# A change to a kernel

A Trainium2 kernel in raw Bass. Each change is traced through the code before it is run; then its result is given, and at the end why.

## The inputs

From the reference program:

~~~python
D_MODEL = 1024
BATCH = 1
SEQ = 256
DEPTH = 2
D_MIX = D_MODEL
HG_HEADS = 4
HG_DK = 128
HG_DV = 128
HG_W = HG_HEADS * HG_DV
HG_CHUNK = 64
NSA_HEADS = 8
NSA_KV_HEADS = 2
NSA_DH = 64
NSA_G = NSA_HEADS // NSA_KV_HEADS
NSA_W = NSA_HEADS * NSA_DH
KV_W = NSA_KV_HEADS * NSA_DH
CMP_BLOCK = 32
CMP_STRIDE = 16
CMP_HIDDEN = 128
SLC_BLOCK = 64
SLC_TOPK = 16
SLC_Q_BLOCK = 64
WINDOW = 512
Q_BLOCK = 128
FORCE_SCORE = 1e4
ROPE_THETA = 500000.0
ROPE_DIM = NSA_DH // 4
PLE_DIM = 256
RMS_EPS = 1e-6
IN_SPLITS = (HG_W,) * 5 + (NSA_W,) + (KV_W,) * 6 + (3 * NSA_HEADS, NSA_W)
IN_COLS = 5 * HG_W + NSA_W + 6 * KV_W + 3 * NSA_HEADS + NSA_W
N_EVEN = (DEPTH + 1) // 2
N_ODD = DEPTH // 2
LRU_WIDTH = D_MODEL // 2
LRU_HEADS = 8
LRU_HEAD_DIM = LRU_WIDTH // LRU_HEADS
LRU_CONV = 4
LRU_C = 8.0
LRU_MIN_RAD = 0.9
LRU_MAX_RAD = 0.999
SC_WIDTH = D_MODEL // 2
SC_CONV = 3
EVEN_IN = 2 * LRU_WIDTH + 3 * SC_WIDTH
SGU_WIDTH = D_MODEL // 2
SGU_HEADS = 8
CHUNK = 128
FOX_HEADS = 8
def setup_inputs(seed=0):
    out = dict(first_inputs(seed))
    for name, value in second_inputs(seed + 1).items():
        if name != "x":
            out[name + "_2"] = value
    return out
def setup_inputs(seed=0):
    import zlib
    import numpy as np
    out = dict(_drawn_inputs(seed))
    spreads = {}
    factors = {'hgrn_onorm_g': 4.602,
     'nsa_qnorm_g': 8.0,
     'nsa_knorm_g': 8.0,
     'cmp_pe': 4.902,
     'ple_norm_g': 5.378,
     'lru_ba_2': 8.0,
     'lru_bx_2': 5.257,
     'sgu_norm_2': 5.59,
     'fox_bf_2': 4.945,
     'sgu_b_2': 2.892}
    for name, (base, spread) in spreads.items():
        noise = np.random.default_rng([zlib.crc32(name.encode()), seed]).standard_normal(out[name].shape)
        drawn = base * np.exp(spread * noise) if base else spread * noise
        out[name] = __import__('jax').numpy.asarray(drawn.astype(out[name].dtype))
    for name, factor in factors.items():
        out[name] = (out[name] * factor).astype(out[name].dtype)
    return out
~~~

## The kernel

This version passes the check below. Parts that the changes do not touch are left out, as marked.

~~~python
from contextlib import ExitStack
import numpy as np
import concourse.bass as bass
from concourse import mybir
P = 128
T = 256
NT = T // P
D = 1024
ND = D // P
DEPTH = 2
HALF = 512
NH4 = HALF // P
IN1 = 4376
PLE = 256
FF = 2816
NFF = FF // P
# ... lines 17 to 111 left out
    def put(key, src, c0, n, split=True):
# ... lines 113 to 128 left out
LOADS, LOAD_NO, SPLIT_NO = panel_plan()
# ... lines 130 to 133 left out
SPLIT_KEYS = list(SPLIT_NO)
def build(nc, a, out):
    fills = {}
    bank_fills = [0] * 8
    with ExitStack() as ctx:
        def sb(name, cols, dt=F32):
            return ctx.enter_context(nc.sbuf_tensor(name, [P, cols], dt))
        sems = {}
        def sem(name):
            if name not in sems:
                sems[name] = ctx.enter_context(nc.semaphore(name))
            return sems[name]
        PS = ctx.enter_context(nc.psum_tensor("ps", [P, 4096], F32))
        ps = [PS[:, 512 * b:512 * (b + 1)] for b in range(8)]
# ... lines 148 to 169 left out
        VC = sb("vectors", NVT * P)
# ... lines 171 to 175 left out
        SPC = sb("lru_rate", 40)
# ... lines 177 to 196 left out
        UK = sb("k_rope_terms", 1024)
        KZ = sb("k_padded", 2048)
# ... lines 199 to 203 left out
        SS = sb("small", 256)
# ... lines 205 to 253 left out
        FINAL, OUT, TS = UK[:, :], KZ, SS[:, 0:8]
# ... lines 255 to 257 left out
        def full(eng, name):
            b, k = fills[name]
            eng.wait_ge(psum_full[b], k + 1)
# ... lines 261 to 265 left out
        def bank(name):
            return ps[fills[name][0]]
# ... lines 268 to 270 left out
        for name, rows in VEC_ROWS:
# ... lines 272 to 276 left out
            while done_rows < rows:
                at = VEC_AT[name] + done_rows
                n = min(rows - done_rows, P - at % P)
                for c0 in ((0, 64) if wide64 else (0,)):
                    vec_dmas.append((at // P, at % P, n, c0, c0 + (64 if wide64 else P),
# ... lines 282 to 327 left out
        taps_ready, first_back_done = sem("ffn_first_taps_ready"), sem("ffn_second_taps_done")
        silu_ready, act_ready = sem("ffn_silu_ready"), sem("ffn_hidden_ready")
        down_done, half_done = sem("ffn_down_done"), sem("half_by_token_done")
# ... lines 331 to 337 stand in the diff
        ones, head_ones = const("ones"), const("head_ones")
        ffn_base = {}
        gains = {2 * l: ("norm_g", 8 * l) for l in range(DEPTH)}
# ... lines 341 to 350 left out
        up_halves = [PS[:, 1024 * h:1024 * (h + 1)].rearrange("p (j s t) -> p j s t", j=2, s=2) for h in range(2)]
# ... lines 352 to 360 left out
        def _(pe):
# ... lines 362 to 377 left out
            def freed(key, when, place):
                panel_free[key] = when
                while next_split[0] < len(SPLIT_KEYS):
# ... lines 381 to 385 left out
                    if loaded_before not in SPLIT_NO and loaded_before not in panel_free:
                        break
                    split_from[q] = place
# ... lines 389 to 392 left out
            def split(key):
                pe.wait_ge(low_ready, SPLIT_NO[key] + 1)
            def raw_panel(key, nk=ND, n=512):
                return raw[LOAD_NO[key] % SLOTS][:, 0:nk * n].rearrange("p (k n) -> p k n", k=nk)
            def parts(key, nk=ND, n=256):
                s = SPLIT_NO[key] % SLOTS
# ... lines 399 to 403 left out
            def chunk(dst, w, col, mixed=None, normed=None):
                for k in range(ND):
                    if mixed is not None:
                        pe.wait_ge(y_ready, 4 * mixed + k // 2 + 1)
                    if normed is not None:
                        pe.wait_ge(xn_ready, 8 * normed + k + 1)
# ... lines 410 to 423 left out
            def two_chunks(name, b, key, mixed=None, normed=None):
                begin(name, b)
                split(key)
                for j in range(2):
                    ins = chunk(ps[b][:, j * T:(j + 1) * T], parts(key), j * P, mixed if j == 0 else None,
                                normed if j == 0 else None)
                done(name, ins)
                release(key)
            def first_two(names, b, keys, nidx, sum_bank=0, sum_at=None):
                x = [(uh[k], ul[k]) if nidx in gains else (xh3[:, k, :], xl3[:, k, :]) for k in range(ND)]
                for i in range(2):
                    if names:
                        begin(names[i], b[i])
                    split(keys[i])
                    for k in range(ND):
# ... lines 439 to 444 left out
                        for j in range(2):
                            ins = product3(ps[b[i]][:, j * T:(j + 1) * T],
                                           [t[:, k, j * P:(j + 1) * P] for t in parts(keys[i])],
                                           x[k], k == 0 and j == 0, True, skip_group_check=True)
                    if names:
                        done(names[i], ins)
# ... lines 451 to 457 stand in the diff
                    split(key)
                    if normed:
                        pe.wait_ge(xn_ready, NKH * (h + 1))
                    for n in range(NT):
# ... lines 462 to 467 stand in the diff
                        freed(key, (half_done, halves[0]), len(order_of) - 1)
                        if between:
                            between()
                release(keys[1])
# ... lines 472 to 540 left out
            def scores(tag, u, q, keys, forget=None):
# ... lines 542 to 544 left out
                for n in range(NT):
                    w, c = (n + 1) * P, n * P
                    for r in range(2):
                        h = slice(64 * r, 64 * r + 64)
                        pe.matmul(ps[b[r]][:, c:c + w], q[h, n * P:(n + 1) * P], keys[h, r, 0:w],
# ... lines 550 to 563 left out
            def masks(tag, j):
                for r in range(2):
                    begin(f"{tag}W{r}_{j}", 2 + r)
                    begin(f"{tag}D{r}_{j}", 4 + r)
# ... lines 568 to 571 left out
            def scores_of_kinds(tag, j, q, keys):
                for n, w, b, name in ((1, T, 2, "W"), (0, P, 4, "D")):
                    for r in range(2):
                        h = slice(64 * r, 64 * r + 64)
                        ins = pe.matmul(ps[b + r][:, 0:2 * w].rearrange("p (k s) -> p k s", k=2),
                                        q[h, n * P:(n + 1) * P], keys[h, :, r, 0:w], start=False, stop=True,
# ... lines 578 to 621 left out
            for l in range(DEPTH):
# ... lines 623 to 625 left out
                else:
                    first_two([f"hf{g}_{l}" for g in range(2)], (1, 2), [(f"hf{g}", l) for g in range(2)], nidx,
                              0, (1, 1))
                    for g in range(2):
                        two_chunks(f"hq{g}_{l}", 3 + g, (f"hq{g}", l), normed=nidx if g == 0 else None)
                tokens([f"hi{n}_{l}" for n in range(NT)], 5, [(f"hi{h}", l) for h in range(2)], normed=l == 0)
# ... lines 632 to 663 left out
                def gate_chunk():
                    if not gate_chunks:
                        return
                    name, g, j = gate_chunks.pop(0)
                    key = (f"{name}{g}", l)
                    b = 6 if key[0] == "hgo0" else 0
                    if j == 0:
                        begin(f"{name}{g}_{l}", b)
                        split(key)
                    ins = chunk(ps[b][:, j * T:(j + 1) * T], parts(key), j * P)
                    if j == 1:
                        done(f"{name}{g}_{l}", ins)
                        release(key)
                        todo(("copy", f"{name}{g}"))
# ... lines 678 to 700 left out
                tokens([f"vv{n}_{l}" for n in range(NT)], 5, [(f"vv{h}", l) for h in range(2)], VV,
# ... lines 702 to 712 left out
                    ins = pe.matmul(ps[3][:, kv * 32:(kv + 1) * 32], HP[:, kv * P:(kv + 1) * P],
                                    const("sum_of_four"), start=True, stop=True)
# ... lines 715 to 724 stand in the diff
                product(f"vc_{l}", 3, 64, HIDV[:, :], W2[:, P:P + 64])
                todo(("cmp_kv",))
                gate_chunk()
# ... lines 728 to 738 left out
                gate_chunk()
# ... lines 740 to 756 left out
                gate_chunk()
# ... lines 758 to 771 left out
                gate_chunk()
# ... lines 773 to 783 left out
                gate_chunk()
# ... lines 785 to 818 left out
                def turned(u):
                    turn(f"n{l}", u, pidx + u)
                    todo(("turned", u))
                gate_chunk()
                todo(("normalise", 0))
                todo(("normalise", 1))
                masks(f"n{l}", 1)
                pair_scores(1)
                turned(0)
                gate_chunk()
                turned(1)
                todo(("normalise", 2))
                todo(("mix", 0))
                todo(("normalise", 3))
                gate_chunk()
# ... lines 834 to 837 left out
                turned(2)
                todo(("mixed_high", 0))
                gate_chunk()
                turned(3)
                todo(("normalise", 4))
                todo(("mixed_low", 0))
                todo(("mix", 1))
                todo(("normalise", 5))
                todo(("mixed_high", 1))
                todo(("mixed_low", 1))
                gate_chunk()
# ... lines 849 to 856 left out
                turned(4)
                output_rows(0, range(0, 4))
                turned(5)
                todo(("normalise", 6))
# ... lines 861 to 897 left out
            for l in range(DEPTH):
                L = DEPTH + l
                todo = noting(L)
                if l == 0:
                    def panels(*names):
                        for name, b in names:
                            for g in range(2):
                                two_chunks(f"{name}{g}", b + g, (f"{name}{g}", L),
                                           normed=nidx if (name, g) == ("ga", 0) else None)
                    first_two(["xa0", "xa1"], (1, 2), [("xa0", L), ("xa1", L)], nidx, 0, (1, 1))
# ... lines 908 to 920 left out
                else:
                    first_two(["fq0", "fq1"], (1, 2), [("fq0", L), ("fq1", L)], nidx, 0, (1, 2))
                    for g in range(2):
                        two_chunks(f"fk{g}", 3 + g, (f"fk{g}", L), normed=nidx if g == 0 else None)
                    landed(("ff", L))
# ... lines 926 to 931 left out
                    release(("ff", L))
                    tokens(["zg0", "zg1"], 0, [("zg0", L), ("zg1", L)])
# ... lines 934 to 943 left out
                    for g in range(2):
                        two_chunks(f"zu{g}", 5 + g, (f"zu{g}", L))
# ... lines 946 to 952 left out
                    def pair_scores(p):
# ... lines 954 to 962 left out
                        for n, w, b, name in ((1, T, 2, "W"), (0, P, 4, "D")):
# ... lines 964 to 987 left out
                    def weigh(u):
                        b = 1 + u // 2
                        if u == 0:
                            drained(pe, "fv1")
# ... lines 992 to 999 left out
                    def output_rows(g, ks):
                        key, b = (f"wo{g}", L), out_banks[g]
# ... lines 1002 to 1004 left out
                        for j in range(2):
                            for k in ks:
                                pe.wait_ge(y_ready, 4 * L + k // 2 + 1)
# ... lines 1008 to 1013 left out
                    def turned(u):
                        turn("f", u, pidx + u)
                        todo(("turned", u))
                    def first_value_half():
# ... lines 1018 to 1020 left out
                        todo(("normalise", 1))
                        mix_tokens(1)
                        pair_scores(1)
# ... lines 1024 to 1033 stand in the diff
                    turned(2)
                    todo(("normalise", 3))
                    output_rows(1, range(0, 4))
                    turned(3)
# ... lines 1038 to 1046 left out
                    normed_last[nidx] = "fv1"
                nidx += 1
                if l == 0:
                    output(f"wm_{l}_", L)
# ... lines 1051 to 1053 left out
                q0 = SPLIT_NO[("gate", l, 0)]
# ... lines 1055 to 1077 left out
                def residual_by_token():
                    for n in range(NT):
                        for h in range(2):
                            b = 4 + 2 * n + h
                            begin(f"res{n}{h}", b)
# ... lines 1083 to 1085 left out
                def down_by_token(par, w, close):
                    for n in range(NT):
                        t = slice(n * P, (n + 1) * P)
                        for h in range(2):
# ... lines 1090 to 1093 left out
                            if close:
                                done(f"res{n}{h}", ins)
# ... lines 1096 to 1173 left out
        def _(act):
# ... lines 1175 to 1179 left out
            def f(dst, src, func, **kw):
                return nc.scalar.activation(dst, src, func, **kw)
# ... lines 1182 to 1192 left out
            def split_high(place, most=len(SPLIT_KEYS)):
                while next_high[0] < most:
                    q = next_high[0]
                    key = SPLIT_KEYS[q]
                    if q >= SLOTS and split_from.get(q, 1 << 30) > place or len(key) == 3 and \
                            key not in (("gate", key[1], 0), ("value", key[1], 0)):
                        break
                    n = LOAD_NO[key]
                    high_part(n, q % SLOTS, panel_size(n), panel_free[SPLIT_KEYS[q - SLOTS]] if q >= SLOTS else None)
                    high_from[q] = place
                    next_high[0] += 1
# ... lines 1204 to 1219 left out
            def unscaled_high(nidx, g):
                for c in (2 * g, 2 * g + 1):
                    f(uh[c], h3[:, c, :], ACT.Identity, scale=vec(gains[nidx][0], gains[nidx][1] + c)).then_inc(uh_ready, 1)
# ... lines 1223 to 1236 left out
            def norm(nidx):
                full(act, f"ms{nidx}")
                f(RINV[:, :], bank(f"ms{nidx}")[:, 0:T], ACT.Ln, bias=EPSC[:, 0:1],
                  scale=1.0 / D).then_inc(free(f"ms{nidx}"), 1)
                drained(act, f"ms{nidx}")
                f(RINV[:, :], RINV[:, :], ACT.Exp, scale=-0.5).then_inc(rinv_ready, 1)
                if nidx < 4 * DEPTH:
                    input_high(nidx)
            def head_rinv(names, dst, width, n):
                for j, name in enumerate(names):
                    full(act, name)
                    w = n // len(names)
                    f(dst[:, j * w:(j + 1) * w], bank(name)[:, 0:w], ACT.Ln, bias=EPSC[:, 0:1],
                      scale=1.0 / width).then_inc(free(name), 1)
                drained(act, names[-1])
                return f(dst, dst, ACT.Exp, scale=-0.5)
            def exps(tag, u, pidx):
                bb = pidx % 2
                act.wait_ge(nmax_ready, 4 * DEPTH + u + 1)
                act.wait_ge(*turned[pidx - 2])
# ... lines 1257 to 1283 left out
            tile, r, n, c0, c1, src = gain_dma
            act.dma_start(vrows[r:r + n, tile, c0:c1], src).then_inc(gain_rows_landed, 16)
            turned = {}
# ... lines 1287 to 1289 left out
            for g in range(4):
                full(act, f"x{g}")
                for c in (2 * g, 2 * g + 1):
                    f(first_uh[c], bank(f"x{g}")[:, (c % 2) * T:(c % 2 + 1) * T], ACT.Identity,
                      scale=vec("norm_g", c)).then_inc(uh_ready, 1)
# ... lines 1295 to 1317 left out
            f(RINV[:, :], bank("ms0")[:, 0:T], ACT.Ln, bias=EPSC[:, 0:1], scale=1.0 / D).then_inc(free("ms0"), 1)
            drained(act, "ms0")
            f(RINV[:, :], RINV[:, :], ACT.Exp, scale=-0.5).then_inc(rinv_ready, 1)
# ... lines 1321 to 1325 left out
            for l in range(DEPTH):
# ... lines 1327 to 1353 left out
                for place, step, *arg in agenda[l]:
                    if step == "copy" and arg[0] in tanh_dest:
# ... lines 1356 to 1361 left out
                        f(tanh_dest[arg[0]], dest[arg[0]], ACT.Tanh, scale=0.5).then_inc(gate_tanh_ready, 1)
# ... lines 1363 to 1382 left out
                    elif step == "gates":
                        for n in range(NT):
# ... lines 1385 to 1387 left out
                            f(gates[:, n, :], bank(name)[:, 2 * P:VV], ACT.Exp, scale=-1.0).then_inc(free(name), 1)
# ... lines 1389 to 1395 left out
                    elif step == "hidden":
                        full(act, f"hid_{l}")
                        f(SS[:, 0:64], bank(f"hid_{l}")[:, 0:64], ACT.Exp, scale=-1.0).then_inc(hid_exp_ready, 1)
# ... lines 1399 to 1441 left out
                    elif step == "gate_tanh":
                        drained(act, f"hgo0_{l}")
                        drained(act, f"hgo1_{l}")
                        f(SG[:, :], SG[:, :], ACT.Tanh, scale=0.5).then_inc(sig_ready, 1)
# ... lines 1446 to 1453 left out
                    if not parts_out and (not in_units or step == "turned" and arg[0] % 2 == 1):
                        split_high(place, len(SPLIT_KEYS) if kv_in else SPLIT_NO[("hz1" if kk_in else "hgo0", l)])
# ... lines 1456 to 1466 left out
                for g in range(4):
                    name = f"pg{g}_{l}"
                    s = slice(g * 512, (g + 1) * 512)
                    full(act, name)
# ... lines 1471 to 1476 left out
            for l in range(DEPTH):
                if l == 0:
# ... lines 1479 to 1483 left out
                    def first_tap(c, src, dst, w, bias):
                        return f(dst, src, ACT.Identity, scale=w, bias=bias)
# ... lines 1486 to 1493 left out
                    for g in range(2):
                        full(act, f"ga{g}")
# ... lines 1496 to 1498 left out
                    for name, dst, bias in (("lr", HZ, "lru_ba_2"), ("li", NZ, "lru_bx_2")):
                        for g in range(2):
                            full(act, f"{name}{g}")
# ... lines 1502 to 1508 left out
                    for c in range(4):
                        ins = f(QR[:, c * T:(c + 1) * T], HZ[:, c * T:(c + 1) * T], ACT.Tanh,
                                scale=SPC[:, 4 + c:5 + c])
                    ins.then_inc(act_part, 1)
                    for c in range(4):
                        ins = f(QN[:, c * T:(c + 1) * T], HZ[:, c * T:(c + 1) * T], ACT.Exp, scale=SPC[:, c:c + 1])
# ... lines 1515 to 1521 left out
                    for g in range(2):
                        full(act, f"vb{g}")
# ... lines 1524 to 1530 left out
                    full(act, "bp0")
                    split_after("bp0")
                    full(act, "bp1")
                    mixed_high(DEPTH, ["bp0", "bp1"], (2, 3))
                    split_after("bp1")
                else:
# ... lines 1537 to 1548 left out
                    for g in range(2):
                        full(act, f"fk{g}")
# ... lines 1551 to 1558 left out
                    for place, step, *arg in agenda[DEPTH + l]:
                        if step == "scores":
                            if arg[0] == 0:
                                for k in range(2):
                                    exps_of_kind("f", 0, k, 8)
                        elif step == "turned":
                            turned_copies("f", arg[0], pidx + arg[0])
                            if arg[0] < 2:
                                exps_of_kind("f", 1, arg[0], 8 + 1)
                        elif step == "sg1":
                            mixed_high(DEPTH + l, None, (0, 1))
                        elif step == "zg":
                            for n in range(NT):
                                full(act, f"zg{n}")
# ... lines 1573 to 1576 left out
                        elif step == "fv":
                            copy_out("fv0", vh[:, 0, :], bank("fv0")[:, :])
                            copy_out("fv1", vh[:, 1, :], bank("fv1")[:, :])
                        elif step == "fo":
                            mixed_high(DEPTH + l, ["fo0", "fo1"], (2 + arg[0],))
                        elif step == "zg_norm":
                            log_exp()
                            act.wait_ge(dve_part, 4)
                            link(f(NT16[:, :], NT16[:, :], ACT.Ln, bias=EPSC[:, 0:1], scale=1.0 / 64))
                            f(NT16[:, :], NT16[:, :], ACT.Exp, scale=-0.5).then_inc(act_part, 1)
                        elif step == "zu":
                            g = arg[0]
# ... lines 1589 to 1595 stand in the diff
                    drained(act, f"wm_{l}_{g}")
                squares(nidx, output_drained, lambda g: split_after(f"wm_{l}_{g}"))
                split_after(f"wm_{l}_3")
                up0 = ffn_base[l]
                w0, b0 = VEC_AT["ffn_conv_w_2"] + l * 3 * 2 * NFF, VEC_AT["ffn_conv_b_2"] + l * 2 * NFF
                n0, q0 = LOAD_NO[("gate", l, 0)], SPLIT_NO[("gate", l, 0)]
# ... lines 1602 to 1607 left out
                def taps(par, i, half, src):
                    for j in range(2):
                        c = 2 * half + j
                        m = i * 4 + (2 * par + j + half * NFF)
                        ins = f(glu[par][:, c, :], src[:, j, :], ACT.Identity,
                                scale=VC[:, bass.ds(m + (w0 + 2 * 2 * NFF), 1)],
# ... lines 1614 to 1638 left out
                def last_round(i):
# ... lines 1640 to 1650 left out
                    split_high(order_of[f"ffn_up{l}"], min(q0 + 3 * FF_ROUNDS + 1, len(SPLIT_KEYS)))
# ... lines 1652 to 1671 left out
            log_exp()
            for n in range(NT):
                for h in range(2):
                    full(act, f"res{n}{h}")
                    ins = f(KQ[:, h * 512:(h + 1) * 512], bank(f"res{n}{h}")[:, :], ACT.Square,
                            accum_out=TS[:, 2 * n + h:2 * n + h + 1])
                ins.then_inc(token_squares, 1)
                act.wait_ge(token_squares_added, n + 1)
                link(f(TS[:, 4 + n:5 + n], TS[:, 4 + n:5 + n], ACT.Ln, bias=EPSC[:, 0:1], scale=1.0 / D))
# ... lines 1681 to 1688 stand in the diff
            steps = [0]
            V = nc.vector
            def step(ins):
# ... lines 1692 to 1700 left out
            def normed(nidx, gain, g0):
                dve.wait_ge(rinv_ready, nidx + 1)
                if nidx > 0:
                    full(dve, normed_last[nidx - 1])
# ... lines 1705 to 1726 left out
            def scale_out(name, dst, factor=None):
                full(dve, name)
# ... lines 1729 to 1739 left out
            def split_low(place, most=len(SPLIT_KEYS)):
                while next_low[0] < most and next_low[0] in high_from and high_from[next_low[0]] <= place:
                    q = next_low[0]
                    n = LOAD_NO[SPLIT_KEYS[q]]
                    low_part(n, q % SLOTS, q + 1, panel_size(n))
                    next_low[0] += 1
            def split_after(name):
                split_low(order_of[name])
            def row_max(tag, u, pidx):
                bb = pidx % 2
                for r in range(2):
                    full(dve, f"{tag}S{r}_{u}")
                b = fills[f"{tag}S0_{u}"][0]
                both = PS[:, 512 * b:512 * (b + 2)].rearrange("p (r s) -> p r s", r=2)
# ... lines 1754 to 1757 left out
            def row_max_of_kinds(tag, j):
                for n, name in ((1, "W"), (0, "D")):
                    for r in range(2):
                        full(dve, f"{tag}{name}{r}_{j}")
                    b, w = fills[f"{tag}{name}0_{j}"][0], (n + 1) * P
                    both = PS[:, 512 * b:512 * (b + 2)].rearrange("p (r s) -> p r s", r=2)[:, :, 0:2 * w]
# ... lines 1764 to 1766 left out
            def normalise(tag, u, pidx, gate=None):
# ... lines 1768 to 1792 left out
            def add_quarter(name, g):
                full(dve, name)
# ... lines 1795 to 1824 left out
            def add_down(nidx):
                place = order_of["ffn_up0"]
# ... lines 1827 to 1918 left out
            for l in range(DEPTH):
                if l > 0:
                    split_after(f"pg3_{l - 1}")
                    normed(2 * l, "norm_g", 8 * l)
# ... lines 1923 to 1936 left out
                def level(n, g):
                    name = f"lv{n}_{g}_{l}"
                    full(dve, name)
# ... lines 1940 to 1981 left out
                for place, kind, *arg in agenda[l]:
                    if kind == "level":
                        level(*arg)
                        if arg == [0, 1]:
                            split_low(place)
# ... lines 1987 to 2002 left out
                    elif kind == "gates":
                        split_low(place)
# ... lines 2005 to 2008 left out
                    elif kind == "q_norm":
# ... lines 2010 to 2012 left out
                        for tab, terms in (("cos", QR[:, :]), ("sin", UW[:, 1024:2048])):
                            ins = V.tensor_tensor(v3(terms, 4), v3(QN, 4),
# ... lines 2015 to 2021 stand in the diff
                            step(V.scalar_tensor_tensor(KN[:, s], KN[:, s], vec("nsa_knorm_g", 3 * l + 1 + j),
                                                        UK[:, 512 + j * T:512 + (j + 1) * T], ALU.mult, ALU.mult))
# ... lines 2024 to 2029 left out
                    elif kind == "hidden":
                        split_low(place, SPLIT_NO[("hgo1", l)] + 1)
# ... lines 2032 to 2035 left out
                                        ALU.mult).then_inc(free(f"hid_{l}"), 1)
                        drained(dve, f"hid_{l}")
# ... lines 2038 to 2043 stand in the diff
                                        bank(f"vc_{l}")[:, 0:64].unsqueeze(1).to_broadcast([P, 8, 64]),
                                        ALU.mult).then_inc(free(f"vc_{l}"), 1)
# ... lines 2046 to 2057 left out
                    elif kind == "cmp_softmax":
                        name = f"cs_{l}"
                        full(dve, name)
# ... lines 2061 to 2082 left out
                    elif kind == "scores":
                        row_max_of_kinds(f"n{l}", arg[0])
                    elif kind == "normalise":
                        u = arg[0]
                        g0 = 8 * (u % 2 + 1) + 2 * (u // 2)
                        normalise(f"n{l}", u, 8 * l + u, gates[:, :, g0:g0 + 2])
                    elif kind == "on_half":
                        name = f"on0_{l}"
                        full(dve, name)
                        V.scalar_tensor_tensor(Y[:, 1024:1536], bank(name)[:, :], 0.5, NZ[:, 0:512],
                                               ALU.mult, ALU.mult).then_inc(free(name), 1)
                    elif kind == "mix":
                        s = slice(arg[0] * 512, (arg[0] + 1) * 512)
                        dve.wait_ge(gate_tanh_ready, 4 * l + arg[0] + 1)
# ... lines 2097 to 2101 left out
                    elif kind == "nsa_gate":
                        s = slice(arg[0] * 512, (arg[0] + 1) * 512)
                        dve.wait_ge(gate_tanh_ready, 4 * l + arg[0] + 3)
                        link(V.scalar_tensor_tensor(NZ[:, s], VH[:, s], 1.0, NZ[:, s], ALU.add, ALU.mult))
                    elif kind == "mixed_low":
                        mixed_low(l, arg[0])
                    elif kind == "on":
                        name = f"on1_{l}"
                        full(dve, name)
# ... lines 2111 to 2115 left out
                    if (kind, *arg) == ("copy", "hgo0"):
                        split_low(place, SPLIT_NO[("hgo1", l)] + 1)
                    elif kind == "k_square":
                        split_low(place, SPLIT_NO[("hgo0", l)])
                    elif kind not in ("level", "k_pad") and (kind, *arg) != ("copy", "hz0") and not parts_out and (
                            not in_units or kind == "scores" and arg[0] < 3 or (kind, *arg) in (("mixed_low", 2), ("normalise", 7))):
                        split_low(place)
                add_out(f"wo_{l}_", "", 2 * l + 1)
                normed(2 * l + 1, "ple_norm_g", 8 * l)
# ... lines 2125 to 2144 left out
            for l in range(DEPTH):
                if l == 0:
                    split_after(f"pg3_{DEPTH - 1}")
                    normed(nidx, "mix0_norm_2", 0)
# ... lines 2149 to 2179 left out
                    for c in range(4):
# ... lines 2181 to 2183 left out
                        if c == 1:
                            full(dve, "cp0")
# ... lines 2186 to 2191 left out
                    for g in range(2):
                        full(dve, f"cp{g}")
                        split_after(f"cp{g}")
                    for g in range(2):
                        drained(dve, f"cp{g}")
                        full(dve, f"vb{g}")
# ... lines 2198 to 2208 left out
                    for g in range(2):
                        full(dve, f"bp{g}")
# ... lines 2211 to 2217 left out
                else:
                    split_after("down3_0")
                    normed(nidx, "mix1_norm_2", 0)
# ... lines 2221 to 2236 left out
                    full(dve, "fl")
# ... lines 2238 to 2255 left out
                    in_first = False
                    for place, kind, *arg in agenda[DEPTH + l]:
                        if kind == "scores":
                            row_max_of_kinds("f", arg[0])
                            if arg[0] == 0:
# ... lines 2261 to 2268 left out
                        elif kind == "normalise":
                            normalise("f", arg[0], 8 * DEPTH + arg[0])
# ... lines 2271 to 2274 left out
                        elif kind == "wt":
                            for g in range(2):
                                full(dve, f"wt{g}")
# ... lines 2278 to 2281 left out
                        elif kind in ("sg0", "sg1"):
                            g = int(kind[2])
                            full(dve, kind)
# ... lines 2285 to 2300 left out
                        elif kind == "fo":
                            g = arg[0]
                            full(dve, f"fo{g}")
                            V.tensor_copy(Y[:, 1024 + g * 512:1024 + (g + 1) * 512],
                                          bank(f"fo{g}")[:, :]).then_inc(free(f"fo{g}"), 1)
# ... lines 2306 to 2312 stand in the diff
                    add_out(f"wm_{l}_", "", nidx)
                else:
                    add_odd_output(nidx)
                split_after(f"wm_{l}_3")
                w0 = VEC_AT["ffn_conv_w_2"] + l * 3 * 2 * NFF
                n0, q0, up0 = LOAD_NO[("gate", l, 0)], SPLIT_NO[("gate", l, 0)], ffn_base[l]
# ... lines 2319 to 2321 left out
                normed(nidx, "ffn_norm_2", 8 * l)
# ... lines 2323 to 2401 left out
                next_low[0] = q0 + 3 * FF_ROUNDS
                if l < DEPTH - 1:
                    add_down(nidx)
# ... lines 2405 to 2419 stand in the diff
                pool.dma_start(vrows[r:r + n, tile, c0:c1], src).then_inc(pool_vec_landed, 16)
            half_rows = [(h + a, h + 8 - a) for h in (0, 64) for a in (0, 8)]
            for l in range(DEPTH):
# ... lines 2423 to 2429 left out
        def _(sp):
            def slot_empty(n):
                if n >= SLOTS:
                    key = LOADS[n - SLOTS][0]
                    if key in SPLIT_NO:
                        sp.wait_ge(low_ready, SPLIT_NO[key] + 1)
                    else:
                        sp.wait_ge(*panel_free[key])
            def load_panel(n):
                (name, l, *r), src, c0, cols = LOADS[n]
# ... lines 2440 to 2442 left out
                if src == "cmp_w1":
                    w, c0 = w[c0], 0
                elif src in ("gate", "value"):
                    c0 = r[0] * T + (FF if src == "value" else 0)
                elif src == "down":
                    w, c0, cols = w[r[0] * T:(r[0] + 1) * T], 0, D
                nk = w.shape[0] // P
                parts = [(c0, cols)] if len(LOADS[n][0]) == 3 else pieces(name, c0, cols)
# ... lines 2451 to 2455 left out
                for c, m in parts:
                    sp.dma_start(dst[:, :, at:at + m],
# ... lines 2458 to 2461 left out
            for h in range(2):
                sp.dma_start(xt[:, :, HALF * h:HALF * (h + 1)], xsrc[:, :, HALF * h:HALF * (h + 1)]).then_inc(x_landed[h], 16)
                c0 = LOADS[0][2]
                sp.dma_start(v3(RAW, SLOTS * ND)[:, NKH * h:NKH * (h + 1), :],
                             first[:, NKH * h:NKH * (h + 1), c0:c0 + T]).then_inc((half_landed, panel_landed[0])[h], 16)
            load_panel(1)
            load_panel(2)
            for tile, r, n, c0, c1, src in vec_dmas[1::2]:
                sp.dma_start(vrows[r:r + n, tile, c0:c1], src).then_inc(vec_landed, 16)
            load_panel(3)
            load_panel(4)
            sp.dma_start(CN[:, 2 * P:], a["const_table"][:, 2 * P:]).then_inc(const_landed, 16)
            sp.dma_start(ptok.rearrange("p (l n) d -> p l n d", l=DEPTH),
                         a["p"][:, 0].rearrange("l (n p) d -> p l n d", p=P)).then_inc(p_landed, 16)
            sp.dma_start(LM[:, :], a["mask_table"]).then_inc(masks_landed, 16)
            sp.dma_start(BF[0:8, 0:1], a["fox_bf_2"].rearrange("a h -> h a")).then_inc(bias_landed, 16)
            def ffn(l):
                n0, q0 = LOAD_NO[("gate", l, 0)], SPLIT_NO[("gate", l, 0)]
                def round_loads(par, i):
                    for kind in range(3):
                        n = n0 + 3 * par + 2 + kind
                        sp.wait_ge(low_ready, 6 * i + (q0 + 3 * par + kind))
# ... lines 2484 to 2490 left out
                        sp.dma_start(dst, src).then_inc(panel_landed[n % SLOTS], 16)
                for n in range(n0 + 2, n0 + 8):
                    load_panel(n)
                with sp.Fori(1, FF_ROUNDS // 2) as i:
# ... lines 2495 to 2497 left out
            for n, (key, *_) in enumerate(LOADS):
# ... lines 2499 to 2501 left out
                if name == "cmp0":
                    if l > 0:
                        b, k = fills[f"vc_{l - 1}"]
                        sp.wait_ge(psum_full[b], k + 1)
                    for c0, kv in ((0, 0), (64, 0), (P, 1)):
                        sp.dma_start(W2[:, c0:c0 + 64], a["cmp_w2"][l, kv]).then_inc(w2_landed, 16)
                if name == "ga1":
                    sp.wait_ge(bd_zeroed, 1)
                    for at, w in ((0, "lru_wa_2"), (512, "lru_wx_2")):
                        src = a[w][0].rearrange("(c r) i j -> r i c j", r=2)
                        for r in range(2):
                            dst = PB[64 * r:64 * r + 64, at:at + 512].rearrange("p (c m) -> p c m", c=4)
                            sp.dma_start(dst[:, :, 64 * r:64 * r + 64], src[r]).then_inc(bd_landed, 16)
                if name == "fk0":
                    sp.dma_start(FINAL, a["final_norm_2"].unsqueeze(0).to_broadcast([P, D])).then_inc(gain_landed, 16)
                    sp.dma_start(PT[:, 0:1024].rearrange("p (h s) -> p h s", h=8),
                                 a["sgu_w_2"][0].rearrange("h t s -> t h s")).then_inc(sgu_landed, 16)
                    for h in range(8):
                        r, c = h % 2, h // 2
                        sp.dma_start(AC[64 * r:64 * r + 64, c * P:(c + 1) * P],
                                     a["sgu_b_2"][0, h:h + 1, :].to_broadcast([64, P])).then_inc(bt_landed, 16)
# ... lines 2523 to 2529 stand in the diff
        "mix0_w_out_2", "mix1_norm_2", "mix1_w_in_2", "sgu_norm_2", "sgu_w_2", "sgu_b_2", "fox_bf_2",
        "mix1_w_out_2", "ffn_norm_2", "ffn_up_2", "ffn_conv_w_2", "ffn_conv_b_2", "ffn_down_2", "final_norm_2"]
def kernel(**inputs):
# ... lines 2533 to 2541 left out
    out = nc.dram_tensor("out", (1, T, D), F32, kind="ExternalOutput").ap()
# ... lines 2543 to 2545 left out
~~~

## The check

Each version is built for the chip and then run in the instruction-level simulator with its race detector on. The run must end, and the outputs must be finite and agree with the reference within bounds. A version can fail by a data race, a semaphore race, a deadlock, NaN or inf, wrong values, a read of memory that it has not written, or a refusal by the build. The simulator fills memory that was never written with NaN and refuses most reads of bytes that still belong to an earlier tile. The race detector takes semaphore waits and drains, with what follows from them, as order. Queue order serves between TensorE's matmuls and transposes, except in the row-tile case below; on another engine it does not order a compute instruction's write after an earlier compute instruction's read, whatever the distance. It also counts as data races, when nothing orders them, two engines on one PSUM bank and 32-partition quadrant, reads included; two matmuls from different row tiles of one tiling mode into one bank and quadrant; and two Pool instructions in which different Q7 cores both read or both write the same 16 partitions, the cores being counted from each operand's start partition. A wait on an engine's compute instruction covers its earlier compute instructions. Most reads of SBUF or PSUM bytes last written under another tensor's name are refused, padding included.

## Change 1, to the kernel above

~~~diff
--- before.py
+++ after.py
@@ -331,7 +331,7 @@
         out_stored = sem("out_stored")
         gain_landed, token_out = sem("final_gain_landed"), sem("out_by_token_ready")
         token_squares, token_squares_added = sem("out_squares_ready"), sem("out_squares_added")
-        token_rinv = sem("out_rinv_ready")
+        token_rinv, token_gained, token_scaled = sem("out_rinv_ready"), sem("out_half_by_gain"), sem("out_half_scaled")
         dve_step, act_step = sem("vector_step"), sem("scalar_step")
         BF = sb("forget_bias", 1)
         glu = [v3(t, 4) for t in (SG, HZ)]
@@ -451,7 +451,7 @@
                         release(keys[i])
                     else:
                         ins.then_inc(psum_full[b[i]], 1)
-            def tokens(names, b, keys, cols=HALF, between=None, normed=False):
+            def tokens(names, b, keys, cols=HALF, between=None, normed=False, amid=None):
                 for n in range(NT):
                     begin(names[n], b + n)
                 for h, key in enumerate(keys):
@@ -462,6 +462,8 @@
                         ins = by_token(ps[b + n][:, 0:cols], parts(key, NKH, cols), n, h)
                         if h == 1:
                             done(names[n], ins)
+                            if n == 0 and amid:
+                                amid()
                     if h == 0:
                         ins.then_inc(half_done, 1)
                         halves[0] += 1
@@ -715,10 +717,10 @@
                 done(f"hid_{l}", ins)
                 todo(("hidden",))
                 gate_chunk()
+                gate_chunk()
                 some(2)
                 todo(("k_norm",))
                 todo(("q_norm",))
-                gate_chunk()
                 pe.wait_ge(w2_landed, 48 * (l + 1))
                 pe.wait_ge(hidden_ready, l + 1)
                 product(f"kc_{l}", 5, 32, W2[:, 0:P], HID[:, 0:32])
@@ -1024,10 +1026,12 @@
                         turned(0)
                     pair_scores(0)
                     todo(("normalise", 0))
-                    tokens(["fv0", "fv1"], 0, [("fv0", L), ("fv1", L)], between=first_value_half)
+                    def second_value_half():
+                        turned(1)
+                        todo(("normalise", 2))
+                    tokens(["fv0", "fv1"], 0, [("fv0", L), ("fv1", L)], between=first_value_half,
+                           amid=second_value_half)
                     todo(("fv",))
-                    turned(1)
-                    todo(("normalise", 2))
                     output_rows(0, range(0, 4))
                     weigh(0)
                     weigh(1)
@@ -1589,7 +1593,8 @@
                             full(act, f"zu{g}")
                             f(SG[:, g * 512:(g + 1) * 512], bank(f"zu{g}")[:, :],
                               ACT.Gelu_apprx_tanh).then_inc(free(f"zu{g}"), 1)
-                        split_high(place)
+                        if (step, *arg) != ("turned", 1):
+                            split_high(place)
                 def output_drained(g):
                     if l == 1 and g < 3:
                         split_after(f"wm_{l}_{g}")
@@ -1681,8 +1686,11 @@
                 f(TS[:, 4 + n:5 + n], TS[:, 4 + n:5 + n], ACT.Exp, scale=-0.5).then_inc(token_rinv, 1)
             act.wait_ge(token_out, 1)
             act.dma_start(out[0, 0:P, :], OUT[:, 0:D]).then_inc(out_stored, 16)
-            act.wait_ge(token_out, 3)
-            act.dma_start(out[0, P:2 * P, HALF:D], OUT[:, D + HALF:2 * D]).then_inc(out_stored, 16)
+            act.wait_ge(token_rinv, NT)
+            act.wait_ge(token_gained, 1)
+            f(OUT[:, D:D + HALF], OUT[:, D:D + HALF], ACT.Copy, scale=TS[:, 5:6]).then_inc(token_scaled, 1)
+            act.wait_ge(token_scaled, 1)
+            act.dma_start(out[0, P:2 * P, 0:HALF], OUT[:, D:D + HALF]).then_inc(out_stored, 16)
             act.wait_ge(out_stored, 16 * 3)
         @block.vector
         def _(dve):
@@ -2015,7 +2023,6 @@
                                                   const(tab).unsqueeze(1).to_broadcast([P, 4, T]), ALU.mult)
                         ins.then_inc(rope_ready, 1)
                     elif kind == "k_norm":
-                        split_low(place, SPLIT_NO[("hz0", l)] + 1)
                         dve.wait_ge(k_rinv_ready, l + 1)
                         for j in range(2):
                             s = slice(j * T, (j + 1) * T)
@@ -2038,6 +2045,7 @@
                         V.tensor_copy(HIDV[:, :].rearrange("p (g r c) -> p g r c", g=2, r=4),
                                       HID[:, 32:64].rearrange("p (g c) -> p g c", g=2).unsqueeze(2)
                                       .to_broadcast([P, 2, 4, 16])).then_inc(hidden_ready, 1)
+                        split_low(place, SPLIT_NO[("hz0", l)] + 1)
                     elif kind == "cmp_kv":
                         full(dve, f"vc_{l}")
                         V.tensor_tensor(v3(VCB, 8), const("head16").unsqueeze(2).to_broadcast([P, 8, 64]),
@@ -2306,7 +2314,7 @@
                             mixed_low(DEPTH + l, 2 + g)
                         if (kind, *arg) != ("turned", 0):
                             in_first = (kind, *arg) == ("zu", 1) or in_first and (kind, *arg) != ("scores", 1)
-                        if not in_first:
+                        if not in_first and (kind, *arg) != ("turned", 1):
                             split_low(place)
                 nidx += 1
                 if l == 0:
@@ -2405,15 +2413,17 @@
             dve.wait_ge(gain_landed, 16)
             for n in range(NT):
                 b = fills[f"res{n}0"][0]
+                if n == 1:
+                    full(dve, f"res{n}0")
+                    V.tensor_tensor(OUT[:, D:D + HALF], bank(f"res{n}0")[:, :], FINAL[:, 0:HALF],
+                                    ALU.mult).then_inc(token_gained, 1)
                 dve.wait_ge(token_squares, n + 1)
                 V.tensor_tensor(TS[:, 4 + n:5 + n], TS[:, 2 * n:2 * n + 1], TS[:, 2 * n + 1:2 * n + 2],
                                 ALU.add).then_inc(token_squares_added, 1)
                 dve.wait_ge(token_rinv, n + 1)
-                for h in range(2) if n == 1 else range(1):
-                    w = HALF if n == 1 else D
-                    V.scalar_tensor_tensor(OUT[:, n * D + h * w:n * D + (h + 1) * w],
-                                           PS[:, 512 * b + h * w:512 * b + (h + 1) * w], TS[:, 4 + n:5 + n],
-                                           FINAL[:, h * w:(h + 1) * w], ALU.mult, ALU.mult).then_inc(token_out, 1)
+                c0 = HALF * n
+                V.scalar_tensor_tensor(OUT[:, n * D + c0:(n + 1) * D], PS[:, 512 * b + c0:512 * b + D],
+                                       TS[:, 4 + n:5 + n], FINAL[:, c0:D], ALU.mult, ALU.mult).then_inc(token_out, 1)
         @block.gpsimd
         def _(pool):
             for tile, r, n, c0, c1, src in vec_dmas[0::2]:
@@ -2523,7 +2533,7 @@
                 if name == "value" and r == [0]:
                     ffn(l)
             sp.wait_ge(token_out, 2)
-            sp.dma_start(out[0, P:2 * P, 0:HALF], OUT[:, D:D + HALF]).then_inc(out_stored, 16)
+            sp.dma_start(out[0, P:2 * P, HALF:D], OUT[:, D + HALF:2 * D]).then_inc(out_stored, 16)
 _INS = ["x", "p", "norm_g", "w_in", "hgrn_lb", "hgrn_onorm_g", "nsa_qnorm_g", "nsa_knorm_g", "cmp_pe", "cmp_w1",
         "cmp_w2", "w_out", "ple_norm_g", "w_pg", "w_pp", "mix0_norm_2", "mix0_w_in_2", "lru_conv_w_2",
         "lru_conv_b_2", "lru_wa_2", "lru_ba_2", "lru_wx_2", "lru_bx_2", "lru_lambda_2", "sconv_w_2", "sconv_b_2",
~~~

### Trace

1. The hunks in order.
- New semaphores `token_gained` and `token_scaled`.
- `tokens` gains `amid`, called after `done(names[0])` in the second half (h == 1, n == 0).
- Layer part: one `gate_chunk()` moves ahead of `some(2)`, `k_norm` and `q_norm`.
- Fox part: `turned(1)` and `todo(("normalise", 2))` move from after `tokens(["fv0", "fv1"])` into its middle.
- Scalar agenda: `split_high(place)` is skipped for `("turned", 1)`.
- Scalar tail: the second store becomes a Copy with scale `TS[:, 5:6]` over `OUT[:, D:D + HALF]`, then a store of those columns.
- Vector `k_norm`/`hidden`: `split_low(place, SPLIT_NO[("hz0", l)] + 1)` moves to the end of `hidden`.
- Vector agenda: `split_low` is skipped for `("turned", 1)`.
- Vector tail: for n == 1 a `tensor_tensor` reads bank `res10` early. One `scalar_tensor_tensor` per n follows.
- Sync tail: its store covers `OUT[:, D + HALF:2 * D]`.

2. `amid` in `tokens`. The order on the TensorE queue becomes: first half of fv0 and fv1, `between`, h = 1 n = 0 products, `done("fv0")`, `turned(1)`, note `normalise 2`, n = 1 products, `done("fv1")`, `todo(("fv",))`. Can the agenda deadlock? The scalar and vector agendas follow the `todo` order, so "turned 1" now precedes "fv" on all of them. On ScalarE, "turned" with arg 1 runs `turned_copies` and `exps_of_kind("f", 1, 1, 9)`. Their row maxima come from `scores` of pair 1, noted in `first_value_half`, which is earlier. Neither needs fv1. The bank used by `turn` is in lines left out; banks 0 and 1 hold fv0 and fv1, and nothing printed puts the turn there.

3. Skipping the splits at `("turned", 1)`. Formerly this place came after `fv`. Now `split_high` and `split_low` there would fall between the fv halves. `next_high` and `next_low` are cursors, so a later place takes up the same panels: "fv" follows at once with `split_high(place)`. The vector side calls `split_low` at its later places whenever `not in_first`. `split_low` needs `high_from[q] <= place`, and a skipped high split gets the later place. `output_rows(0, ...)` comes after `fv`, so no TensorE wait before it depends on the skipped split, as far as printed.

4. The moved `gate_chunk`. After `todo(("hidden",))` two chunks run before `k_norm` is noted. Can the second wait on `low_ready` that only a later vector step gives? The split for `hz0` used to sit in `k_norm`. It now ends `hidden`, whose own waits are on `hid_{l}`, finished by `done(f"hid_{l}", ins)` ahead of both chunks. `hidden` also starts with `split_low(place, SPLIT_NO[("hgo1", l)] + 1)`. The contents of `gate_chunks` are left out, so which key is second is unseen. No printed line forms a cycle. The `hidden` writes of HIDV still precede `hidden_ready`; the split follows them on VectorE and touches only panels.

5. Output tail, stores and counts. `token_out`: n = 0 gives 1, n = 1 gives 2. ScalarE waits 1 and stores rows 0 to 127. SyncE waits 2 and stores columns 512 to 1023 of the second rows from `OUT[:, 1536:2048]`, which n = 1 writes, since `c0 = HALF` gives `n * D + c0 = 1536`. ScalarE stores columns 0 to 511. Three increments of 16 meet `16 * 3`. The whole output is covered.

6. Values of the new half. VectorE writes `OUT[:, 1024:1536] = bank(res10) * FINAL[:, 0:512]`; ScalarE multiplies by `TS[:, 5:6]`, which is the rinv for n = 1. Order: `act.wait_ge(token_rinv, NT)` covers the Exp that wrote TS[5], and `token_gained` covers the product. `token_scaled` covers the Copy before the DMA. The Copy works in place in SBUF with a per-partition scale, which the activation form takes. The values agree with the old product up to rounding.

7. The early read of `res10`. `residual_by_token` uses `b = 4 + 2 * n + h`, so res00, res01, res10, res11 are banks 4, 5, 6, 7. VectorE for n = 1 now does
`full(dve, f"res{n}0")`, then `V.tensor_tensor(OUT[:, D:D + HALF], bank(f"res{n}0")[:, :], ...)`, a read of bank 6 on all 128 partitions. Only afterwards comes `dve.wait_ge(token_squares, n + 1)`.

8. Who else is on bank 6? ScalarE's n = 1 trip runs `full(act, "res10")` and then `f(KQ[:, 0:512], bank("res10")[:, :], ACT.Square, ...)`, a read of bank 6 in all four quadrants. Is there an edge between the two reads?
- ScalarE before VectorE: the last value VectorE waited for was `token_rinv` 1, incremented by the n = 0 Exp, which is before the n = 1 Squares. `token_squares` 2 comes from the Square of res11 and is waited on only after the new product.
- VectorE before ScalarE: the last wait of ScalarE before the n = 1 Square is `token_squares_added` 1, given by VectorE's n = 0 add, before the new product. `token_gained` is waited on only after the loop.
- `full` waits on `psum_full[b]`, which TensorE increments; it orders both readers after the matmul but not against each other.

No semaphore closes the pair in either direction.

9. How close are they in time? After the n = 0 Exp, ScalarE goes directly to the bank 6 Square. VectorE first does the 1024-column n = 0 `scalar_tensor_tensor` over banks 4 and 5, then bank 6. A read of 512 columns on ScalarE may be over by then, or not. The order is timing only. The Trainium skill's PSUM page counts any two engines on one bank and quadrant as a collision, ScalarE reading with VectorE reading included, and says to guard by bank and quadrant. The check counts the same.

10. Other pairs in the tail. The n = 0 `scalar_tensor_tensor` reads banks 4 and 5 while ScalarE may be on banks 6 and 7: different banks, and ordered after its Squares by `token_squares` 1. The n = 1 `scalar_tensor_tensor` has `c0 = 512`, so it reads bank 7 alone, after `token_squares` 2 and `token_rinv` 2. The old code read bank 6 only after those waits. The product's read of FINAL is covered by `gain_landed`.

11. Weighing. The rearranged agendas show no printed cycle, though some of their lines are left out. Sums, counts and store ranges of the tail are right. The bank 6 reads by VectorE and ScalarE are unordered on every schedule, so a race report in the output tail is the expected first failure, even though the values would come out right in a run without overlap.

Verdict before the run: it fails with a data race (chance of passing: 5 in 100).

### Result

The version failed with a data race.

~~~text
PsumBankConflict: PSUM bank conflict (core 0): DVE READ(ps) and the earlier Activation READ(ps) both use PSUM bank 6, partitions 0-31, and nothing orders them: the earlier instruction is Activation instruction #804 and engine DVE is only synchronized with Activation instructions through #803.
Prior Instruction I-8271 : ACT Activation wait:S[psum_full6]>=42 out=[dt.float32@forget_key_set+1024:[[2048, 128], [1, 512]], dt.float32@small_set+2:[[256, 128], [1, 1]]] in=[dt.float32@ps_set+3072:[[4096, 128], [1, 512]], 0, 1, 0] func=ActivationFunctionType.Square 
Current Instruction I-10345 : DVE TensorTensor wait:S[psum_full6]>=42 out=[dt.float32@k_padded_set+1024:[[2048, 128], [1, 512]]] in=[dt.float32@ps_set+3072:[[4096, 128], [1, 512]], dt.float32@k_rope_terms_set:[[1024, 128], [1, 512]]] op=AluOpType.mult  update:S[out_half_by_gain]++1
~~~

## Trying a fix

Steps 7 and 8 found this: offset 3072 is bank 6, Activation #804 (I-8271) is the `res10` Square into `TS[:, 2:3]`, and DVE I-10345 is the early product, covered only through #803. The product must follow `token_squares` 2; placed after the add, it still precedes the `token_rinv` wait.

~~~diff
--- before.py
+++ after.py
@@ -2414,11 +2414,11 @@
             for n in range(NT):
                 b = fills[f"res{n}0"][0]
+                dve.wait_ge(token_squares, n + 1)
+                V.tensor_tensor(TS[:, 4 + n:5 + n], TS[:, 2 * n:2 * n + 1], TS[:, 2 * n + 1:2 * n + 2],
+                                ALU.add).then_inc(token_squares_added, 1)
                 if n == 1:
                     full(dve, f"res{n}0")
                     V.tensor_tensor(OUT[:, D:D + HALF], bank(f"res{n}0")[:, :], FINAL[:, 0:HALF],
                                     ALU.mult).then_inc(token_gained, 1)
-                dve.wait_ge(token_squares, n + 1)
-                V.tensor_tensor(TS[:, 4 + n:5 + n], TS[:, 2 * n:2 * n + 1], TS[:, 2 * n + 1:2 * n + 2],
-                                ALU.add).then_inc(token_squares_added, 1)
                 dve.wait_ge(token_rinv, n + 1)
                 c0 = HALF * n
~~~

`token_squares` 2 comes from the `res11` Square, and a wait on it covers the earlier `res10` Square, so the bank 6 reads are ordered. The add still feeds the Ln and Exp before the product, ScalarE waits for `token_gained` only after its loop, and all counts stay, so no cycle arises. What remains is a fault that the early stop hid, such as the in-place Copy or the final values; that seems unlikely. Chance of passing: 89 in 100.

The patched version passed the check.

The run confirms that the product after `token_squares` 2 is ordered, and that the other hunks pass together, though no run tested one alone; the patched version was not run on a chip. The try's "must" is too strong, since any order between the two bank 6 reads, either way round, would do. The fault is cured with more order than the pair needs: the product also waits for the `res11` Square and follows the add, giving up a possible overlap with that Square. It may still run beside ScalarE's Ln and Exp.

## Why change 1 failed

The rule is in the check's description and in the Trainium skill's PSUM page: two engines on one bank and quadrant need an order between them, reads included. A common wait for the matmul gives none. Before the change, VectorE read `res10` in the output tail only after `token_squares` and `token_rinv` had reached 2. On trn2, overlapping reads of this kind raise a collision error and mostly return wrong data, near the edge of the overlap even without the error; whether these two reads overlap on a chip was not tried.

The trace in hindsight. Steps 7 and 8 decided it.

Step 3 is false in "“fv” follows at once": `second_value_half` notes `("normalise", 2)` after `turned(1)`, so that entry stands between. The printed `split_high(place)` is skipped only for `("turned", 1)` and would run there, still before `fv`. In step 8, "the last wait of ScalarE" and "the last value VectorE waited for" hold only for waits on the other reader: `full` for bank 6 comes later on both engines, and the step's third point rightly finds that it orders neither read against the other.

Steps 2, 3 and 4 rested partly on left-out lines (the turn bank, the later waits, the contents of `gate_chunks`). The patched version's pass, with those hunks kept, settles their doubts for the simulator.

To carry over. When a PSUM read or write is added or moved, list every other engine's reads and writes of the same bank and quadrant, and find the waits or drains that order each pair, in either direction; both waiting for the same matmul orders neither against the other.
